# A change to a kernel

A Trainium2 kernel in Tile. Each change is traced through the code before it is run; then its result is given, and at the end why.

## The inputs

From the reference program:

~~~python
D_MODEL = 1024
BATCH = 1
SEQ = 1024
DEPTH = 2
CHUNK = 64
N_A_LAYERS = DEPTH // 2
N_B_LAYERS = DEPTH - N_A_LAYERS
RET_HEADS = 8
RET_QK_DIM = D_MODEL // RET_HEADS
RET_V_DIM = 2 * RET_QK_DIM
RET_QK_WIDTH = RET_HEADS * RET_QK_DIM
RET_WIDTH = RET_HEADS * RET_V_DIM
RET_IN_WIDTH = 2 * RET_QK_WIDTH + 2 * RET_WIDTH
DIFF_HEADS = 8
DIFF_HEAD_DIM = D_MODEL // (2 * DIFF_HEADS)
DIFF_V_DIM = 2 * DIFF_HEAD_DIM
DIFF_QK_WIDTH = DIFF_HEADS * 2 * DIFF_HEAD_DIM
DIFF_WIDTH = DIFF_HEADS * DIFF_V_DIM
DIFF_IN_WIDTH = DIFF_QK_WIDTH + DIFF_WIDTH
KV_WIDTH = DIFF_QK_WIDTH + DIFF_WIDTH
ROPE_THETA = 10000.0
Q_BLOCK = 128
EPS = 1e-6
kernel_name = "yoco_retention_diffattn_sandwich"
_drawn_inputs = setup_inputs
def setup_inputs(seed: int = 0) -> dict:
    key = jax.random.key(seed)
    ks = jax.random.split(key, 16)
    f32 = jnp.float32
    def nrm(k, shape, scale):
        return jax.random.normal(k, shape, f32) * scale
    return {
        "x": nrm(ks[0], (BATCH, SEQ, D_MODEL), 1.0),
        "pre_norm": 1.0 + nrm(ks[1], (DEPTH, D_MODEL), 0.02),
        "post_norm": 1.0 + nrm(ks[2], (DEPTH, D_MODEL), 0.02),
        "w_in_a": nrm(ks[3], (N_A_LAYERS, D_MODEL, RET_IN_WIDTH), D_MODEL ** -0.5),
        "w_out_a": nrm(ks[4], (N_A_LAYERS, RET_WIDTH, D_MODEL), RET_WIDTH ** -0.5),
        "kv_norm": 1.0 + nrm(ks[5], (D_MODEL,), 0.02),
        "w_kv": nrm(ks[6], (D_MODEL, KV_WIDTH), D_MODEL ** -0.5),
        "w_in_b": nrm(ks[7], (N_B_LAYERS, D_MODEL, DIFF_IN_WIDTH), D_MODEL ** -0.5),
        "lam_q1": nrm(ks[8], (N_B_LAYERS, DIFF_HEAD_DIM), 0.1),
        "lam_k1": nrm(ks[9], (N_B_LAYERS, DIFF_HEAD_DIM), 0.1),
        "lam_q2": nrm(ks[10], (N_B_LAYERS, DIFF_HEAD_DIM), 0.1),
        "lam_k2": nrm(ks[11], (N_B_LAYERS, DIFF_HEAD_DIM), 0.1),
        "sub_norm_b": 1.0 + nrm(ks[12], (N_B_LAYERS, DIFF_V_DIM), 0.02),
        "w_out_b": nrm(ks[13], (N_B_LAYERS, DIFF_WIDTH, D_MODEL), DIFF_WIDTH ** -0.5),
    }
def setup_inputs(seed=0):
    import zlib
    import numpy as np
    out = dict(_drawn_inputs(seed))
    spreads = {}
    factors = {'kv_norm': 3.019, 'lam_k1': 8.0, 'lam_q2': 8.0, 'sub_norm_b': 5.363}
    for name, (base, spread) in spreads.items():
        noise = np.random.default_rng([zlib.crc32(name.encode()), seed]).standard_normal(out[name].shape)
        drawn = base * np.exp(spread * noise) if base else spread * noise
        out[name] = __import__('jax').numpy.asarray(drawn.astype(out[name].dtype))
    for name, factor in factors.items():
        out[name] = (out[name] * factor).astype(out[name].dtype)
    return out
~~~

## The kernel

This version passes the check below.

~~~python
import math
from contextlib import ExitStack
from itertools import islice
import numpy as np
import concourse.bass as bass
import concourse.tile as tile
from concourse import mybir
from concourse._compat import with_exitstack
from concourse.masks import make_identity
F32 = mybir.dt.float32
F32R = mybir.dt.float32r
AF = mybir.ActivationFunctionType
ALU = mybir.AluOpType
AX = mybir.AxisListType
P = 128
D = 1024
S = 1024
NC = S // P
NS = D // P
H = 8
DV = 256
EPS = 1e-6
LAM_INIT = 0.8 - 0.6 * math.exp(-0.3 * 1)
NEG = -3.0e38
def f32(ap):
    return ap.bitcast(F32)
@with_exitstack
def yoco_kernel(ctx: ExitStack, tc: tile.TileContext, a: dict):
    nc = tc.nc
    const = ctx.enter_context(tc.tile_pool(name="const", bufs=1))
    sb = ctx.enter_context(tc.tile_pool(name="sb", bufs=1))
    dram = ctx.enter_context(tc.tile_pool(name="dram", bufs=1, space=bass.MemoryType.DRAM))
    psum = ctx.enter_context(tc.tile_pool(name="psum", bufs=1, space=bass.MemoryType.PSUM))
    ogd = dram.tile([S, 2 * D], F32, name="ogd")
    y0d = dram.tile([S, D], F32, name="y0d")
    x2d = dram.tile([S, D], F32, name="x2d")
    og2d = dram.tile([S, D], F32, name="og2d")
    gd = dram.tile([S, D], F32, name="gd")
    uid = iter(range(1 << 30))
    BUFS = {"x": 4, "w": 12, "wa": 4, "st": 4, "k": 6, "v": 3, "m": 48, "u": 3}
    def sbuf(tag, shape, dt, nm):
        return sb.tile(shape, dt, name=f"{nm}_{next(uid)}", tag=tag, bufs=BUFS[tag])
    def xt(shape, nm, dt=F32R):
        return sbuf("x", shape, dt, nm)
    def wt(shape, nm, dt=F32R):
        return sbuf("w", shape, dt, nm)
    def wta(shape, nm, dt=F32R):
        return sbuf("wa", shape, dt, nm)
    def st_(shape, nm):
        return sbuf("st", shape, F32, nm)
    def kt(shape, nm, dt=F32):
        return sbuf("k", shape, dt, nm)
    def sm(n):
        return sbuf("m", [P, n], F32, "m")
    PB = {"g": 2, "s2": 2, "s": 2}
    def ps(tag, n=512):
        return psum.tile([P, n], F32, name=f"p{tag}_{next(uid)}", tag=tag, bufs=PB[tag])
    gains = const.tile([P, 25], F32, name="gains")
    g_pre0, g_pre1, g_kv, g_sub = gains[:, 0:8], gains[:, 8:16], gains[:, 16:24], gains[:, 24:25]
    ident = const.tile([P, P], F32, name="ident")
    mhalf = const.tile([P, 4], F32, name="mhalf")
    rstd = const.tile([P, NC], F32, name="rstd")
    def split(hi, lo, src, scale=None):
        if scale is None:
            nc.scalar.activation(hi, src, AF.Copy)
            nc.vector.tensor_tensor(out=lo, in0=src, in1=f32(hi), op=ALU.subtract)
        else:
            nc.scalar.activation(hi, src, AF.Copy, scale=scale)
            nc.vector.scalar_tensor_tensor(
                out=lo, in0=src, scalar=scale, in1=f32(hi), op0=ALU.mult, op1=ALU.subtract
            )
    def mm3(out, ops, first=True, last=True):
        n = 3 * len(ops)
        i = 0
        for lh, ll, rh, rl in ops:
            for l, r in ((lh, rh), (lh, rl), (ll, rh)):
                nc.tensor.matmul(out, l, r, start=(first and i == 0), stop=(last and i == n - 1))
                i += 1
    def rsqrt(out, in_, mul, add, n=1):
        t = sm(n)
        nc.vector.tensor_scalar(out=t, in0=in_, scalar1=mul, scalar2=add, op0=ALU.mult, op1=ALU.add)
        nc.gpsimd.tensor_tensor(out=out, in0=t, in1=mhalf[:, 0:n], op=ALU.pow)
    tabA = const.tile([P, 2 * S], F32, name="tabA", tag="tab")
    cosA = tabA[:, 0 : NC * 64].rearrange("p (c d) -> p c d", c=NC)
    ssinA = tabA[:, NC * 64 : NC * 192].rearrange("p (c e d) -> p c e d", c=NC, e=2)
    mask = tabA[:, 1536:1664]
    avec, svec, s2vec = (tabA[:, o : o + NC * H].rearrange("p (c h) -> p c h", c=NC) for o in (1664, 1728, 1792))
    dvs = tabA[:, 1856 : 1856 + 2 * H].rearrange("p (a h) -> p a h", a=2)
    xT = [[xt([P, NS, 512], f"xT{th}{hl}") for hl in range(2)] for th in range(2)]
    def load_x(c, parts=1):
        th, o = c // 4, (c % 4) * P
        n = NS // parts
        st = st_([P, NS, P], "stx")
        for i in range(parts):
            sl = slice(i * n, (i + 1) * n)
            nc.sync.dma_start(st[:, sl], a["xT"][c, :, sl])
            split(xT[th][0][:, sl, o : o + P], xT[th][1][:, sl, o : o + P], st[:, sl])
    def stats_x(c):
        xr = st_([P, D], "xr")
        nc.sync.dma_start(xr, a["x"][c * P : (c + 1) * P, :])
        junk = kt([P, D], "junk")
        ssq = sm(1)
        nc.scalar.activation(junk, xr, AF.Square, accum_out=ssq)
        r = rstd[:, c : c + 1]
        rsqrt(r, ssq, 1.0 / D, EPS)
        nc.vector.tensor_scalar(out=avec[:, c, :], in0=dvs[:, 0, :], scalar1=r, scalar2=r, op0=ALU.mult, op1=ALU.mult)
        nc.vector.tensor_scalar(out=svec[:, c, :], in0=dvs[:, 1, :], scalar1=r, scalar2=None, op0=ALU.mult)
        nc.vector.tensor_tensor(out=s2vec[:, c, :], in0=svec[:, c, :], in1=svec[:, c, :], op=ALU.mult)
    def load_qkv(h, s, tiles):
        w = wt([P, 2, 512], f"wq{h}{s}")
        tiles.append(w)
        st = st_([P, 512], "stw")
        nc.sync.dma_start(st, a["wa"][h, s, :, 0:512])
        split(w[:, 0, :], w[:, 1, :], st, g_pre0[:, s : s + 1])
    def load_gate(h, s, tiles):
        if s % 4 == 0:
            w = wta([P, 4, 2, 256], f"wg{h}{s}")
            tiles += [w[:, i] for i in range(4)]
        st = st_([P, 2, 256], "stg")
        nc.sync.dma_start(st, a["wa"][h, s : s + 2, :, 512:768].rearrange("s p c -> p s c"))
        for i in range(2):
            split(tiles[s + i][:, 0], tiles[s + i][:, 1], st[:, i], g_pre0[:, s + i : s + i + 1])
    def load_wa(h):
        wq, wg = [], []
        for s in range(NS):
            load_qkv(h, s, wq)
            if s % 2 == 1:
                load_gate(h, s - 1, wg)
        return wq, wg
    nc.sync.dma_start(gains, a["gains"])
    load_x(0, parts=2)
    wq, wg = [], []
    load_qkv(0, 0, wq)
    load_qkv(0, 1, wq)
    load_x(1)
    for s in range(2, NS):
        load_qkv(0, s, wq)
    make_identity(nc, ident)
    nc.vector.memset(mhalf, -0.5)
    nc.sync.dma_start(dvs, a["dvs"])
    nc.sync.dma_start(cosA, a["cosA"])
    nc.sync.dma_start(ssinA, a["ssinA"])
    stats_x(0)
    for s in range(0, NS, 2):
        load_gate(0, s, wg)
    nc.sync.dma_start(mask, a["mask"])
    load_x(2)
    stats_x(1)
    w_next = (wq, wg)
    def xs(c, s):
        th, o = c // 4, (c % 4) * P
        return xT[th][0][:, s, o : o + P], xT[th][1][:, s, o : o + P]
    def gemm_qkv(pqs, wq, slabs):
        for s in slabs:
            for c, pq in pqs:
                mm3(pq, [(*xs(c, s), wq[s][:, 0, :], wq[s][:, 1, :])], s == 0, s == NS - 1)
    def rotate(u):
        c = u["c"]
        pq, pp, wg = u["pq"], u["pp"], u["wg"]
        a1 = kt([P, 1024], "a1")
        r1, r2 = kt([P, 1024], "r1", F32R), kt([P, 768], "r2", F32R)
        t1, t2, qk, og = (a1[:, i * 256 : i * 256 + 256] for i in range(4))
        u.update(qk=qk, qkT=t1, sc=t2[:, 0:P], og=og)
        u["v"] = r1[:, 0:512].rearrange("p (a d) -> p a d", a=2)
        u["us"] = r1[:, 512:1024].rearrange("p (a d) -> p a d", a=2)
        u["kk"], u["qq"], u["ss"] = (r2[:, i * 256 : i * 256 + 256].rearrange("p (a d) -> p a d", a=2) for i in range(3))
        q4 = pq[:, 0:256].rearrange("p (f e d) -> p f e d", f=2, e=2)
        o4 = lambda t: t.rearrange("p (e f d) -> p f e d", e=2, f=2)
        cb = cosA[:, c, :].unsqueeze(1).unsqueeze(1).to_broadcast([P, 2, 2, 64])
        snb = ssinA[:, c].unsqueeze(2).to_broadcast([P, 2, 2, 64])
        nc.vector.tensor_tensor(out=o4(t1), in0=q4, in1=cb, op=ALU.mult)
        nc.vector.tensor_tensor(out=o4(t2), in0=q4[:, ::-1], in1=snb, op=ALU.mult)
        nc.gpsimd.tensor_tensor(out=qk, in0=t1, in1=t2, op=ALU.add)
        split(u["v"][:, 0, :], u["v"][:, 1, :], pq[:, 256:512], avec[:, c, u["h"] : u["h"] + 1])
    def gate_and_transpose(u):
        c, qk, qkT = u["c"], u["qk"], u["qkT"]
        pgt = u["pp"][:, 0:256]
        mm3(pgt, [(*xs(c, s), u["wg"][s][:, 0, :], u["wg"][s][:, 1, :]) for s in range(NS)])
        pt = ps("s", 256)
        nc.tensor.transpose(pt[:, 0:P], qk[:, 0:P], ident)
        nc.tensor.transpose(pt[:, P:256], qk[:, P:256], ident)
        nc.scalar.activation(qkT, pt, AF.Copy)
        nc.scalar.activation(u["og"], pgt, AF.Silu, scale=rstd[:, c : c + 1])
        if c < NC - 1:
            kk = u["kk"]
            nc.scalar.activation(kk[:, 0, :], qk[:, P:256], AF.Copy)
            nc.gpsimd.tensor_tensor(out=kk[:, 1, :], in0=qk[:, P:256], in1=f32(kk[:, 0, :]), op=ALU.subtract)
        if c > 0:
            qq = u["qq"]
            nc.scalar.activation(qq[:, 0, :], qkT[:, 0:P], AF.Copy)
            nc.gpsimd.tensor_tensor(out=qq[:, 1, :], in0=qkT[:, 0:P], in1=f32(qq[:, 0, :]), op=ALU.subtract)
    def score(u):
        qkT, sc, ss = u["qkT"], u["sc"], u["ss"]
        pS = ps("s", P)
        nc.tensor.matmul(pS, qkT[:, P:256], qkT[:, 0:P], start=True, stop=True)
        nc.vector.tensor_tensor(out=sc, in0=pS, in1=mask, op=ALU.mult)
        nc.scalar.activation(ss[:, 0, :], sc, AF.Copy)
        nc.vector.tensor_tensor(out=ss[:, 1, :], in0=sc, in1=f32(ss[:, 0, :]), op=ALU.subtract)
    state = {}
    def combine(u):
        h, c = u["h"], u["c"]
        v, us, kk, qq, ss, og = (u[x] for x in ("v", "us", "kk", "qq", "ss", "og"))
        g128 = (1.0 - 2.0 ** (-5.0 - h)) ** P
        pU, pk = u["pp"][:, 512:768], u["pp"][:, 768:1024]
        U = state.get("U")
        ops = [(ss[:, 0, :], ss[:, 1, :], v[:, 0, :], v[:, 1, :])]
        if c > 0:
            nc.scalar.activation(us[:, 0, :], U, AF.Copy, scale=g128)
            nc.vector.scalar_tensor_tensor(
                out=us[:, 1, :], in0=U, scalar=g128, in1=f32(us[:, 0, :]), op0=ALU.mult, op1=ALU.subtract
            )
            ops.append((qq[:, 0, :], qq[:, 1, :], us[:, 0, :], us[:, 1, :]))
        mm3(pU, ops)
        if c < NC - 1:
            mm3(pk, [(kk[:, 0, :], kk[:, 1, :], v[:, 0, :], v[:, 1, :])])
            Un = sbuf("u", [P, 256], F32, "U")
            if c == 0:
                nc.vector.tensor_copy(Un, pk)
            else:
                nc.vector.scalar_tensor_tensor(out=Un, in0=U, scalar=g128, in1=pk, op0=ALU.mult, op1=ALU.add)
            state["U"] = Un
        st6, mv, r = sm(6), sm(2), sm(1)
        nc.vector.bn_stats(st6, pU)
        nc.vector.bn_aggr(mv, st6)
        rsqrt(r, mv[:, 1:2], s2vec[:, c, h : h + 1], EPS)
        nc.vector.scalar_tensor_tensor(out=og, in0=pU, scalar=mv[:, 0:1], in1=og, op0=ALU.subtract, op1=ALU.mult)
        nc.vector.tensor_scalar(
            out=og, in0=og, scalar1=r, scalar2=svec[:, c, h : h + 1], op0=ALU.mult, op1=ALU.mult
        )
        nc.sync.dma_start(ogd[c * P : (c + 1) * P, h * DV : (h + 1) * DV], og)
    prev = None
    early = [ps("g"), ps("g")]
    gemm_qkv(list(enumerate(early)), w_next[0], range(NS))
    for i in range(H * NC):
        h, c = divmod(i, NC)
        if c == 0:
            wq, wg = w_next
        u = {"h": h, "c": c, "wg": wg, "pp": ps("s2", 1024)}
        u["pq"] = early[i] if i < 2 else ps("g")
        if i >= 2:
            gemm_qkv([(c, u["pq"])], wq, range(0, NS // 2))
        if prev:
            score(prev)
        if i >= 2:
            gemm_qkv([(c, u["pq"])], wq, range(NS // 2, NS))
        rotate(u)
        if prev:
            combine(prev)
        gate_and_transpose(u)
        prev = u
        if h == 0 and c + 2 < NC:
            if c + 3 < NC:
                load_x(c + 3)
            stats_x(c + 2)
        if c == (1 if h else 5) and h + 1 < H:
            w_next = load_wa(h + 1)
    score(prev)
    combine(prev)
    def load_wo(src, f, gain, hi, lo):
        st = st_([P, D], "sto")
        nc.sync.dma_start(st, src[f * P : (f + 1) * P, :])
        split(hi, lo, st, gain)
        return hi, lo
    def transposed(dst_h, dst_l, src):
        for q in range(2):
            pt = ps("s2", 512)
            for j in range(4):
                f = q * 4 + j
                nc.tensor.transpose(pt[:, j * P : (j + 1) * P], src[:, f * P : (f + 1) * P], ident)
            pv = pt.rearrange("p (j q) -> p j q", j=4)
            split(dst_h[:, q * 4 : q * 4 + 4, :], dst_l[:, q * 4 : q * 4 + 4, :], pv)
    def run(steps, lags):
        for i in range(NC + max(lags)):
            for f, lag in zip(steps, lags):
                if 0 <= i - lag < NC:
                    f(i - lag)
    gp0 = const.tile([P, D], F32, name="gp0", tag="gp")
    nc.sync.dma_start(gp0, a["post"][0:1, :].to_broadcast([P, D]))
    xw = [xt([P, 4, D], f"xw{hl}") for hl in range(2)]
    wo0 = [load_wo(a["woa"], f, None, xw[0][:, f, :], xw[1][:, f, :]) for f in range(4)]
    def wo_pair():
        w = wta([P, 2, D], "wo")
        return w[:, 0], w[:, 1]
    wo0 += [load_wo(a["woa"], f, None, *wo_pair()) for f in range(4, 8)]
    wo1 = []
    x2T = []
    T = {}
    def prep(grp, t):
        og = st_([P, D], "og")
        nc.sync.dma_start(og, ogd[t * P : (t + 1) * P, grp * D : (grp + 1) * D])
        oh, ol = kt([P, NS, P], "oh", F32R), kt([P, NS, P], "ol", F32R)
        transposed(oh, ol, og)
        T[t] = [og, oh, ol]
    def gemm0(t):
        og, oh, ol = T.pop(t)
        y = kt([P, D], "y")
        for hf in range(2):
            py = ps("g")
            cs = slice(hf * 512, hf * 512 + 512)
            mm3(py, [(oh[:, f, :], ol[:, f, :], wo0[f][0][:, cs], wo0[f][1][:, cs]) for f in range(8)])
            nc.scalar.activation(y[:, cs], py, AF.Copy)
        nc.sync.dma_start(y0d[t * P : (t + 1) * P, :], y)
        f = 8 + t
        wo1.append(load_wo(a["woa"], f, None, *((wt([P, D], "woh"), wt([P, D], "wol")) if t < 6 else wo_pair())))
    def gemm1(t):
        ts_ = slice(t * P, (t + 1) * P)
        og, oh, ol = T[t]
        y = kt([P, D], "y")
        nc.sync.dma_start(y, y0d[ts_, :])
        xr = st_([P, D], "xr")
        nc.sync.dma_start(xr, a["x"][ts_, :])
        for hf in range(2):
            py = ps("g")
            cs = slice(hf * 512, hf * 512 + 512)
            mm3(py, [(oh[:, f, :], ol[:, f, :], wo1[f][0][:, cs], wo1[f][1][:, cs]) for f in range(8)])
            nc.vector.tensor_tensor(out=y[:, cs], in0=py, in1=y[:, cs], op=ALU.add)
        ssq, r = sm(1), sm(1)
        nc.scalar.activation(og, y, AF.Square, accum_out=ssq)
        rsqrt(r, ssq, 1.0 / D, EPS)
        nc.vector.scalar_tensor_tensor(out=y, in0=y, scalar=r, in1=gp0, op0=ALU.mult, op1=ALU.mult)
        nc.vector.tensor_tensor(out=xr, in0=y, in1=xr, op=ALU.add)
        nc.sync.dma_start(x2d[ts_, :], xr)
        ssq2, r2 = sm(1), sm(1)
        nc.scalar.activation(og, xr, AF.Square, accum_out=ssq2)
        rsqrt(r2, ssq2, 1.0 / D, EPS)
        nc.scalar.activation(y, xr, AF.Copy, scale=r2)
        T[t] = y
    def fin1(t):
        th, o = t // 4, (t % 4) * P
        if t % 4 == 0:
            x2T.append([xt([P, NS, 512], f"x2T{th}{hl}") for hl in range(2)])
        transposed(x2T[th][0][:, :, o : o + P], x2T[th][1][:, :, o : o + P], T.pop(t))
    run([lambda t: prep(0, t), gemm0], [0, 1])
    tabB = const.tile([P, 2 * S], F32, name="tabB", tag="tab")
    rot = tabB[:, 1024:1792].rearrange("p (a d) -> p a d", a=3)
    cosB = tabB[:, 0 : NC * 32].rearrange("p (c d) -> p c d", c=NC)
    ssinB = tabB[:, NC * 32 : NC * 96].rearrange("p (c e d) -> p c e d", c=NC, e=2)
    nc.sync.dma_start(cosB, a["cosB"])
    nc.sync.dma_start(ssinB, a["ssinB"])
    gp1 = const.tile([P, D], F32, name="gp1", tag="gp")
    nc.sync.dma_start(gp1, a["post"][1:2, :].to_broadcast([P, D]))
    nlam = const.tile([P, 1], F32, name="nlam")
    gsub = const.tile([P, 1], F32, name="gsub")
    gq = const.tile([P, NS], F32, name="gq")
    nc.vector.tensor_scalar(out=gq, in0=g_pre1, scalar1=0.125, scalar2=None, op0=ALU.mult)
    def lambdas():
        lam = st_([P, 256], "lam")
        nc.sync.dma_start(lam, a["lam"].to_broadcast([P, 256]))
        le = sm(2)
        lp = st_([P, 2, 64], "lp")
        lv = lam.rearrange("p (a b d) -> p a b d", a=2, b=2)
        nc.vector.tensor_tensor(out=lp, in0=lv[:, :, 0, :], in1=lv[:, :, 1, :], op=ALU.mult)
        nc.vector.tensor_reduce(out=le, in_=lp, axis=AX.X, op=ALU.add)
        nc.scalar.activation(le, le, AF.Exp)
        nc.vector.tensor_tensor(out=nlam, in0=le[:, 1:2], in1=le[:, 0:1], op=ALU.subtract)
        nc.vector.tensor_scalar(out=nlam, in0=nlam, scalar1=-LAM_INIT, scalar2=None, op0=ALU.add)
        nc.vector.tensor_scalar(out=gsub, in0=g_sub, scalar1=1.0 - LAM_INIT, scalar2=None, op0=ALU.mult)
    def load_gate_b(half, s, w):
        st = st_([P, 512], "stb")
        nc.sync.dma_start(st, a["wbg"][half, s])
        split(w[:, 0, :], w[:, 1, :], st, g_pre1[:, s : s + 1])
        return w
    def load_head(h, s):
        st = st_([P, 384], "stb")
        nc.sync.dma_start(st, a["wbh"][h, s])
        w = wt([P, 2, 384], f"wbh{h}{s}")
        split(w[:, 0, 0:P], w[:, 1, 0:P], st[:, 0:P], gq[:, s : s + 1])
        split(w[:, 0, P:], w[:, 1, P:], st[:, P:], g_kv[:, s : s + 1])
        return w
    def x2s(c, s):
        th, o = c // 4, (c % 4) * P
        return x2T[th][0][:, s, o : o + P], x2T[th][1][:, s, o : o + P]
    def gemm_piece(pq, w, c, s):
        mm3(pq, [(*x2s(c, s), w[s][:, 0, :], w[s][:, 1, :])], s == 0, s == NS - 1)
    w_next = []
    def slab(w, s):
        if w == 1:
            w_next.append(load_gate_b(1, s, wt([P, 2, 512], f"wbg1{s}")))
        elif w < 2 + H:
            w_next.append(load_head(w - 2, s))
    def ahead(w, c, s):
        if s == 0 and 1 <= c <= 4:
            slab(w, c - 1)
        if c == NC - 1 and s < 4:
            slab(w, 4 + s)
    def gate_unit(half, c):
        pq = ps("g")
        for s in range(NS):
            gemm_piece(pq, w_cur, c, s)
            ahead(half + 1, c, s)
        vg = kt([P, 512], "vg")
        nc.scalar.activation(vg, pq, AF.Silu)
        nc.sync.dma_start(gd[c * P : (c + 1) * P, half * 512 : half * 512 + 512], vg)
    for i in range(NC + 1):
        if i < NC:
            prep(1, i)
        if i > 0:
            gemm1(i - 1)
        if i > 1:
            fin1(i - 2)
        if i in (3, 5):
            wg2 = wta([P, 2, 2, 512], "wbg")
            w_next += [load_gate_b(0, i - 3 + k, wg2[:, k]) for k in range(2)]
    w_next += [load_gate_b(0, s, wt([P, 2, 512], f"wbg0{s}")) for s in range(4, NS)]
    w_cur, w_next = w_next, []
    gate_unit(0, 0)
    fin1(NC - 1)
    for u in range(1, 2 * NC):
        if u == NC:
            w_cur, w_next = w_next, []
        gate_unit(u // NC, u % NC)
    lambdas()
    groups = {}
    def group(h, c):
        key = (h, c // 4)
        if key not in groups:
            qk = wta([P, 2, 2, 512], f"qk{h}{c}")
            v = sbuf("v", [P, 4, P], F32, f"v{h}{c}")
            groups[key] = qk, v
        return groups[key]
    def rotate_b(h, c, pq):
        qk, v = group(h, c)
        r = rot
        x4 = pq[:, 0:256].rearrange("p (x e d) -> p x e d", x=4, e=2)
        o4 = lambda t: t.rearrange("p (x e d) -> p x e d", x=4, e=2)
        cb = cosB[:, c, :].unsqueeze(1).unsqueeze(1).to_broadcast([P, 4, 2, 32])
        snb = ssinB[:, c].unsqueeze(1).to_broadcast([P, 4, 2, 32])
        nc.vector.tensor_tensor(out=o4(r[:, 0]), in0=x4, in1=cb, op=ALU.mult)
        nc.vector.tensor_tensor(out=o4(r[:, 1]), in0=x4[:, :, ::-1], in1=snb, op=ALU.mult)
        nc.gpsimd.tensor_tensor(out=r[:, 2], in0=r[:, 0], in1=r[:, 1], op=ALU.add)
        nc.scalar.activation(v[:, c % 4], pq[:, 256:384], AF.Copy)
        return h, c, r
    def transpose_b(h, c, r):
        qk, v = group(h, c)
        o = (c % 4) * P
        pt = ps("s", 256)
        for i in range(2):
            nc.tensor.transpose(pt[:, i * P : (i + 1) * P], r[:, 2, i * P : (i + 1) * P], ident)
        pv = pt.rearrange("p (x k) -> p x k", x=2)
        split(qk[:, :, 0, o : o + P], qk[:, :, 1, o : o + P], pv)
    def scores(u):
        h, b, nk = u["h"], u["b"], u["nk"]
        q, qs = groups[h, b // 4][0][:, 0], slice(b % 4 * P, b % 4 * P + P)
        sc = [ps("s2", 1024) for t in range(2)]
        for c0 in range(0, nk, 512):
            n = min(512, nk - c0)
            k = groups[h, c0 // 512][0][:, 1]
            for i, (ql, kl) in enumerate(((0, 0), (0, 1), (1, 0))):
                for t in range(2):
                    rows = slice(t * 64, t * 64 + 64)
                    nc.tensor.matmul(
                        sc[t][:, c0 : c0 + n], q[rows, ql, qs], k[rows, kl, 0:n], start=(i == 0), stop=(i == 2)
                    )
        nm, s_ = sm(2), sm(2)
        pr = [kt([P, D], f"pr{t}") for t in range(2)]
        for t in range(2):
            nc.vector.memset(sc[t][0:64, nk - 64 : nk], NEG)
            nc.vector.tensor_reduce(out=nm[:, t : t + 1], in_=sc[t][:, :nk], axis=AX.X, op=ALU.max, negate=True)
            nc.scalar.activation(pr[t][:, :nk], sc[t][:, :nk], AF.Exp, bias=nm[:, t : t + 1], accum_out=s_[:, t : t + 1])
        rc, cf = sm(2), sm(1)
        nc.vector.reciprocal(rc, s_)
        nc.vector.tensor_scalar(out=cf, in0=s_[:, 0:1], scalar1=rc[:, 1:2], scalar2=nlam, op0=ALU.mult, op1=ALU.mult)
        w = pr[0][:, :nk]
        nc.vector.scalar_tensor_tensor(out=w, in0=pr[1][:, :nk], scalar=cf, in1=w, op0=ALU.mult, op1=ALU.add)
        u.update(w=w, rc=rc)
    def turn(u, i):
        w = u["w"]
        if i == 0:
            u["wT"] = kt([P, D], "wT")
        k0, k1 = i * 512, min(u["nk"], i * 512 + 512)
        if k0 >= k1:
            return
        pt = ps("s")
        for k in range(k0, k1, P):
            nc.tensor.transpose(pt[:, k - k0 : k - k0 + P], w[:, k : k + P], ident)
        nc.scalar.activation(u["wT"][:, k0:k1], pt[:, : k1 - k0], AF.Copy)
    valued = set()
    def values(u):
        h, b, wT, rc = u["h"], u["b"], u["wT"], u["rc"]
        valued.add((h, b))
        po = ps("s", P)
        for kb in range(b + 1):
            v = groups[h, kb // 4][1]
            nc.tensor.matmul(po, wT[:, kb * P : (kb + 1) * P], v[:, kb % 4], start=(kb == 0), stop=(kb == b))
        o = sbuf("u", [P, 2, P], F32, "o")
        sq, r = sm(1), sm(1)
        nc.scalar.activation(o[:, 0], po, AF.Copy, scale=rc[:, 0:1])
        nc.scalar.activation(o[:, 1], o[:, 0], AF.Square, accum_out=sq)
        rsqrt(r, sq, 1.0 / P, EPS)
        nc.gpsimd.tensor_tensor(out=o[:, 1], in0=o[:, 0], in1=r.to_broadcast([P, P]), op=ALU.mult)
        nc.sync.dma_start(og2d[b * P : (b + 1) * P, h * P : (h + 1) * P], o[:, 1])
    def attend(blocks):
        blocks = [{"h": h, "b": b, "nk": (b + 1) * P} for h, b in blocks]
        a_, b_ = None, None
        for u in blocks + [None, None]:
            pieces = []
            if u:
                pieces.append(lambda: scores(u))
            if a_:
                pieces.append(lambda: values(a_))
            if b_:
                pieces.append(lambda: turn(b_, 0))
                if b_["nk"] > 512:
                    pieces.append(lambda: turn(b_, 1))
            yield pieces
            a_, b_ = b_, u
    wob = {}
    def load_wob(f, hi, lo):
        wob[f] = load_wo(a["wob"], f, gsub, hi, lo)
    def out_prep(t):
        assert (H - 1, t) in valued
        ts_ = slice(t * P, (t + 1) * P)
        og, g = st_([P, D], "og"), st_([P, D], "g")
        nc.sync.dma_start(og, og2d[ts_, :])
        nc.sync.dma_start(g, gd[ts_, :])
        nc.vector.tensor_tensor(out=og, in0=og, in1=g, op=ALU.mult)
        oh, ol = (w.rearrange("p (f q) -> p f q", f=NS) for w in wo_pair())
        for q in range(2):
            pt = ps("s")
            for j in range(4):
                f = q * 4 + j
                nc.tensor.transpose(pt[:, j * P : (j + 1) * P], og[:, f * P : (f + 1) * P], ident)
            pv = pt.rearrange("p (j q) -> p j q", j=4)
            split(oh[:, q * 4 : q * 4 + 4, :], ol[:, q * 4 : q * 4 + 4, :], pv)
        T[t] = oh, ol
    def out_gemm(t):
        ts_ = slice(t * P, (t + 1) * P)
        oh, ol = T.pop(t)
        y = kt([P, D], "y")
        xr = st_([P, D], "xr")
        nc.sync.dma_start(xr, x2d[ts_, :])
        sq2, sq, r = sm(2), sm(1), sm(1)
        junk = spare
        for hf in range(2):
            cs = slice(hf * 512, hf * 512 + 512)
            py = ps("g")
            for f in range(8):
                mm3(py, [(oh[:, f, :], ol[:, f, :], wob[f][0][:, cs], wob[f][1][:, cs])], f == 0, f == 7)
                yield
            nc.scalar.activation(junk, py, AF.Square, accum_out=sq2[:, hf : hf + 1])
            nc.vector.tensor_tensor(out=y[:, cs], in0=py, in1=gp1[:, cs], op=ALU.mult)
        nc.vector.tensor_tensor(out=sq, in0=sq2[:, 0:1], in1=sq2[:, 1:2], op=ALU.add)
        rsqrt(r, sq, 1.0 / D, EPS)
        for hf in range(2):
            cs = slice(hf * 512, hf * 512 + 512)
            nc.vector.scalar_tensor_tensor(out=y[:, cs], in0=y[:, cs], scalar=r, in1=xr[:, cs], op0=ALU.mult, op1=ALU.add)
            nc.sync.dma_start(a["out"][ts_, cs], y[:, cs])
    def outs():
        for t in range(NC):
            if t + 1 < NC:
                out_prep(t + 1)
            yield from out_gemm(t)
    LAG = 2
    att = attend([(h, b) for h in range(H) for b in range(NC)])
    prev = None
    for i in range(H * NC):
        h, c = divmod(i, NC)
        if c == 0:
            w_cur, w_next = w_next, []
        pieces = next(att) if i >= LAG else []
        pq = ps("g", 384)
        for s in range(NS):
            gemm_piece(pq, w_cur, c, s)
            ahead(h + 3, c, s)
            if s == 4 and prev:
                transpose_b(*prev)
            if s % 2 == 1 and s // 2 < len(pieces):
                pieces[s // 2]()
        prev = rotate_b(h, c, pq)
        if h == H - 1:
            if c == 4:
                xw = [xt([P, 4, D], f"wob{hl}") for hl in range(2)]
            if 1 <= c <= 2:
                load_wob(c + 3, wt([P, D], "wobh"), wt([P, D], "wobl"))
            elif c >= 4:
                load_wob(c - 4, xw[0][:, c - 4], xw[1][:, c - 4])
    transpose_b(*prev)
    for f in range(6, 8):
        load_wob(f, wt([P, D], "wobh"), wt([P, D], "wobl"))
    spare = xt([P, 512], "spare", F32)
    out_prep(0)
    og_ = outs()
    for step in att:
        for p in step:
            p()
            for _ in range(3):
                next(og_, None)
    for _ in og_:
        pass
def _constants():
    f = np.float32
    tok = np.arange(S, dtype=f)
    def table(half):
        inv = np.power(f(10000.0), -np.arange(half, dtype=f) / f(half))
        ang = tok[:, None] * inv[None, :]
        return np.cos(ang), np.sin(ang)
    c, s = table(64)
    cosA = np.ascontiguousarray(c.reshape(NC, P, 64).transpose(1, 0, 2))
    s = s.reshape(NC, P, 64).transpose(1, 0, 2)
    ssinA = np.ascontiguousarray(np.stack([-s, s], axis=2))
    c, s = table(32)
    cosB = np.ascontiguousarray(c.reshape(NC, P, 32).transpose(1, 0, 2))
    s = s.reshape(NC, P, 32).transpose(1, 0, 2)
    ssinB = np.ascontiguousarray(np.stack([-s, s], axis=2))
    lg = np.log1p(-np.exp2(-5.0 - np.arange(H)))
    pos = np.arange(P)[:, None] + 1.0
    dvs = np.stack([np.exp(-pos * lg[None, :]) * P**-0.5, np.exp(pos * lg[None, :])], axis=1)
    mask = (np.arange(P)[None, :] >= np.arange(P)[:, None]).astype(f)
    return {
        "cosA": cosA.astype(f),
        "ssinA": ssinA.astype(f),
        "cosB": cosB.astype(f),
        "ssinB": ssinB.astype(f),
        "dvs": np.ascontiguousarray(dvs).astype(f),
        "mask": mask,
    }
def _layout(i):
    x = np.asarray(i["x"])[0]
    xT = x.reshape(NC, P, NS, P).transpose(0, 3, 2, 1)
    w = np.asarray(i["w_in_a"])[0]
    q = w[:, 0:1024].reshape(D, H, 2, 64)
    k = w[:, 1024:2048].reshape(D, H, 2, 64)
    qk = np.stack([q, k], axis=3)
    v = w[:, 2048:4096].reshape(D, H, DV)
    g = w[:, 4096:6144].reshape(D, H, DV)
    wa = np.concatenate([qk.reshape(D, H, 256), v, g], axis=2)
    wa = wa.reshape(NS, P, H, 768).transpose(2, 0, 1, 3)
    wi = np.asarray(i["w_in_b"])[0]
    wkv = np.asarray(i["w_kv"])
    wbg = wi[:, 1024:].reshape(NS, P, 2, 512).transpose(2, 0, 1, 3)
    cols = [wi[:, :1024], wkv[:, :1024], wkv[:, 1024:]]
    wbh = np.stack([m.reshape(NS, P, H, P) for m in cols], axis=3).transpose(2, 0, 1, 3, 4).reshape(H, NS, P, 384)
    pre = np.asarray(i["pre_norm"])
    cols = [pre[0].reshape(NS, P).T, pre[1].reshape(NS, P).T, np.asarray(i["kv_norm"]).reshape(NS, P).T]
    cols.append(np.asarray(i["sub_norm_b"]).reshape(P, 1))
    lam = [np.asarray(i[k]).reshape(1, 64) for k in ("lam_q1", "lam_k1", "lam_q2", "lam_k2")]
    return {
        "x": x,
        "xT": xT,
        "wa": wa,
        "woa": np.asarray(i["w_out_a"])[0],
        "wbg": wbg,
        "wbh": wbh,
        "wob": np.asarray(i["w_out_b"])[0],
        "gains": np.concatenate(cols, axis=1),
        "post": np.asarray(i["post_norm"]),
        "lam": np.concatenate(lam, axis=1),
    }
def kernel(**inputs):
    import concourse.bacc as bacc
    from concourse.bass_utils import run_bass_kernel_spmd
    host = {**_layout(inputs), **_constants()}
    nc = bacc.Bacc("TRN2", target_bir_lowering=False, num_devices=1)
    arrays, aps = {}, {}
    for name, v in host.items():
        v = np.ascontiguousarray(v)
        arrays[f"in_{name}"] = v
        aps[name] = nc.dram_tensor(f"in_{name}", v.shape, mybir.dt.from_np(v.dtype), kind="ExternalInput").ap()
    aps["out"] = nc.dram_tensor("out_0", (S, D), F32, kind="ExternalOutput").ap()
    with tile.TileContext(nc) as tc:
        yoco_kernel(tc, aps)
    r = run_bass_kernel_spmd(nc, [arrays], core_ids=[0])
    return np.asarray(r.results[0]["out_0"]).reshape(1, S, D)
~~~

## The check

Each version is built for the chip and then run in the instruction-level simulator with its race detector on. The run must end, and the outputs must be finite and agree with the reference within bounds. A version can fail by a data race, a semaphore race, a deadlock, NaN or inf, wrong values, a read of memory that it has not written, or a refusal by the build. The simulator fills memory that was never written with NaN and refuses most reads of bytes that still belong to an earlier tile. Tile gives a tile its slot at its first write; tiles of one tag take their slots in the order in which the code first writes them, while other ready work may be reordered; a deadlock over slots is found when the kernel is built.

## Change 1, to the kernel above

~~~diff
--- before.py
+++ after.py
@@ -36,6 +36,7 @@
     x2d = dram.tile([S, D], F32, name="x2d")
     og2d = dram.tile([S, D], F32, name="og2d")
     gd = dram.tile([S, D], F32, name="gd")
+    gad = dram.tile([S, 2 * D], F32, name="gad")
     uid = iter(range(1 << 30))
     BUFS = {"x": 4, "w": 12, "wa": 4, "st": 4, "k": 6, "v": 3, "m": 48, "u": 3}
     def sbuf(tag, shape, dt, nm):
@@ -110,26 +111,20 @@
         w = wt([P, 2, 512], f"wq{h}{s}")
         tiles.append(w)
         st = st_([P, 512], "stw")
-        nc.sync.dma_start(st, a["wa"][h, s, :, 0:512])
+        nc.sync.dma_start(st, a["wa"][h, s])
         split(w[:, 0, :], w[:, 1, :], st, g_pre0[:, s : s + 1])
-    def load_gate(h, s, tiles):
-        if s % 4 == 0:
-            w = wta([P, 4, 2, 256], f"wg{h}{s}")
-            tiles += [w[:, i] for i in range(4)]
-        st = st_([P, 2, 256], "stg")
-        nc.sync.dma_start(st, a["wa"][h, s : s + 2, :, 512:768].rearrange("s p c -> p s c"))
+    wg = {}
+    def load_gate(p, j):
+        w = wta([P, 2, 2, 512], f"wg{p}{j}")
+        st = st_([P, 2, 512], "stg")
+        nc.sync.dma_start(st, a["wg"][p, 2 * j : 2 * j + 2].rearrange("s p c -> p s c"))
         for i in range(2):
-            split(tiles[s + i][:, 0], tiles[s + i][:, 1], st[:, i], g_pre0[:, s + i : s + i + 1])
-    def load_wa(h):
-        wq, wg = [], []
-        for s in range(NS):
-            load_qkv(h, s, wq)
-            if s % 2 == 1:
-                load_gate(h, s - 1, wg)
-        return wq, wg
+            s = 2 * j + i
+            split(w[:, i, 0], w[:, i, 1], st[:, i], g_pre0[:, s : s + 1])
+            wg[p, s] = w[:, i]
     nc.sync.dma_start(gains, a["gains"])
     load_x(0, parts=2)
-    wq, wg = [], []
+    wq = []
     load_qkv(0, 0, wq)
     load_qkv(0, 1, wq)
     load_x(1)
@@ -141,12 +136,12 @@
     nc.sync.dma_start(cosA, a["cosA"])
     nc.sync.dma_start(ssinA, a["ssinA"])
     stats_x(0)
-    for s in range(0, NS, 2):
-        load_gate(0, s, wg)
-    nc.sync.dma_start(mask, a["mask"])
     load_x(2)
     stats_x(1)
-    w_next = (wq, wg)
+    nc.sync.dma_start(mask, a["mask"])
+    for j in range(4):
+        load_gate(0, j)
+    w_next = []
     def xs(c, s):
         th, o = c // 4, (c % 4) * P
         return xT[th][0][:, s, o : o + P], xT[th][1][:, s, o : o + P]
@@ -156,7 +151,7 @@
                 mm3(pq, [(*xs(c, s), wq[s][:, 0, :], wq[s][:, 1, :])], s == 0, s == NS - 1)
     def rotate(u):
         c = u["c"]
-        pq, pp, wg = u["pq"], u["pp"], u["wg"]
+        pq = u["pq"]
         a1 = kt([P, 1024], "a1")
         r1, r2 = kt([P, 1024], "r1", F32R), kt([P, 768], "r2", F32R)
         t1, t2, qk, og = (a1[:, i * 256 : i * 256 + 256] for i in range(4))
@@ -172,15 +167,18 @@
         nc.vector.tensor_tensor(out=o4(t2), in0=q4[:, ::-1], in1=snb, op=ALU.mult)
         nc.gpsimd.tensor_tensor(out=qk, in0=t1, in1=t2, op=ALU.add)
         split(u["v"][:, 0, :], u["v"][:, 1, :], pq[:, 256:512], avec[:, c, u["h"] : u["h"] + 1])
-    def gate_and_transpose(u):
+    def gate(p, c):
+        pg = ps("s2")
+        mm3(pg, [(*xs(c, s), wg[p, s][:, 0, :], wg[p, s][:, 1, :]) for s in range(NS)])
+        sg = sbuf("v", [P, 512], F32, "sg")
+        nc.scalar.activation(sg, pg, AF.Silu, scale=rstd[:, c : c + 1])
+        nc.sync.dma_start(gad[c * P : (c + 1) * P, p * 512 : (p + 1) * 512], sg)
+    def transpose_qk(u):
         c, qk, qkT = u["c"], u["qk"], u["qkT"]
-        pgt = u["pp"][:, 0:256]
-        mm3(pgt, [(*xs(c, s), u["wg"][s][:, 0, :], u["wg"][s][:, 1, :]) for s in range(NS)])
         pt = ps("s", 256)
+        nc.tensor.transpose(pt[:, P:256], qk[:, P:256], ident)
         nc.tensor.transpose(pt[:, 0:P], qk[:, 0:P], ident)
-        nc.tensor.transpose(pt[:, P:256], qk[:, P:256], ident)
         nc.scalar.activation(qkT, pt, AF.Copy)
-        nc.scalar.activation(u["og"], pgt, AF.Silu, scale=rstd[:, c : c + 1])
         if c < NC - 1:
             kk = u["kk"]
             nc.scalar.activation(kk[:, 0, :], qk[:, P:256], AF.Copy)
@@ -201,7 +199,8 @@
         h, c = u["h"], u["c"]
         v, us, kk, qq, ss, og = (u[x] for x in ("v", "us", "kk", "qq", "ss", "og"))
         g128 = (1.0 - 2.0 ** (-5.0 - h)) ** P
-        pU, pk = u["pp"][:, 512:768], u["pp"][:, 768:1024]
+        pp = ps("s2")
+        pU, pk = pp[:, 0:256], pp[:, 256:512]
         U = state.get("U")
         ops = [(ss[:, 0, :], ss[:, 1, :], v[:, 0, :], v[:, 1, :])]
         if c > 0:
@@ -223,44 +222,58 @@
         nc.vector.bn_stats(st6, pU)
         nc.vector.bn_aggr(mv, st6)
         rsqrt(r, mv[:, 1:2], s2vec[:, c, h : h + 1], EPS)
-        nc.vector.scalar_tensor_tensor(out=og, in0=pU, scalar=mv[:, 0:1], in1=og, op0=ALU.subtract, op1=ALU.mult)
-        nc.vector.tensor_scalar(
-            out=og, in0=og, scalar1=r, scalar2=svec[:, c, h : h + 1], op0=ALU.mult, op1=ALU.mult
-        )
+        nc.vector.tensor_scalar(out=r, in0=r, scalar1=svec[:, c, h : h + 1], scalar2=None, op0=ALU.mult)
+        nc.vector.tensor_scalar(out=og, in0=pU, scalar1=mv[:, 0:1], scalar2=r, op0=ALU.subtract, op1=ALU.mult)
         nc.sync.dma_start(ogd[c * P : (c + 1) * P, h * DV : (h + 1) * DV], og)
-    prev = None
-    early = [ps("g"), ps("g")]
-    gemm_qkv(list(enumerate(early)), w_next[0], range(NS))
-    for i in range(H * NC):
-        h, c = divmod(i, NC)
-        if c == 0:
-            wq, wg = w_next
-        u = {"h": h, "c": c, "wg": wg, "pp": ps("s2", 1024)}
-        u["pq"] = early[i] if i < 2 else ps("g")
-        if i >= 2:
-            gemm_qkv([(c, u["pq"])], wq, range(0, NS // 2))
-        if prev:
-            score(prev)
-        if i >= 2:
-            gemm_qkv([(c, u["pq"])], wq, range(NS // 2, NS))
-        rotate(u)
-        if prev:
-            combine(prev)
-        gate_and_transpose(u)
-        prev = u
-        if h == 0 and c + 2 < NC:
-            if c + 3 < NC:
-                load_x(c + 3)
-            stats_x(c + 2)
-        if c == (1 if h else 5) and h + 1 < H:
-            w_next = load_wa(h + 1)
-    score(prev)
-    combine(prev)
     def load_wo(src, f, gain, hi, lo):
         st = st_([P, D], "sto")
         nc.sync.dma_start(st, src[f * P : (f + 1) * P, :])
         split(hi, lo, st, gain)
         return hi, lo
+    def wo_pair():
+        w = wta([P, 2, D], "wo")
+        return w[:, 0], w[:, 1]
+    gates = {(c + 2 if p == 0 else 2 * NC * p + c): (p, c) for p in range(H // 2) for c in range(NC)}
+    late = {2 * NC * p - 5 + j: (p, j) for p in range(1, H // 2) for j in range(4)}
+    early = [ps("g"), ps("g")]
+    gemm_qkv(list(enumerate(early)), wq, range(NS))
+    waiting = []
+    for i in range(2):
+        u = {"h": 0, "c": i, "pq": early[i]}
+        rotate(u)
+        waiting.append(u)
+    for i in range(2, H * NC):
+        h, c = divmod(i, NC)
+        if c == 0:
+            wq, w_next = w_next, []
+        u = {"h": h, "c": c, "pq": ps("g")}
+        parts = [f for w in waiting for f in ((transpose_qk, w), (score, w))]
+        at = {2: 0, 4: 1} if len(parts) == 2 else {1: 0, 3: 1, 5: 2, 7: 3}
+        for s in range(NS):
+            gemm_qkv([(c, u["pq"])], wq, [s])
+            if s in at:
+                f, w = parts[at[s]]
+                f(w)
+        for w in waiting[:-1]:
+            combine(w)
+        rotate(u)
+        combine(waiting[-1])
+        waiting = [u]
+        if i in gates:
+            gate(*gates[i])
+        if i in late:
+            load_gate(*late[i])
+        if h == 0 and c + 1 < NC:
+            load_x(c + 1)
+            stats_x(c)
+        if c == (1 if h else 5) and h + 1 < H:
+            w_next = []
+            for s in range(NS):
+                load_qkv(h + 1, s, w_next)
+        if i == H * NC - 4:
+            wo0 = [load_wo(a["woa"], f, None, *wo_pair()) for f in range(4)]
+    for f in (transpose_qk, score, combine):
+        f(u)
     def transposed(dst_h, dst_l, src):
         for q in range(2):
             pt = ps("s2", 512)
@@ -277,17 +290,18 @@
     gp0 = const.tile([P, D], F32, name="gp0", tag="gp")
     nc.sync.dma_start(gp0, a["post"][0:1, :].to_broadcast([P, D]))
     xw = [xt([P, 4, D], f"xw{hl}") for hl in range(2)]
-    wo0 = [load_wo(a["woa"], f, None, xw[0][:, f, :], xw[1][:, f, :]) for f in range(4)]
-    def wo_pair():
-        w = wta([P, 2, D], "wo")
-        return w[:, 0], w[:, 1]
-    wo0 += [load_wo(a["woa"], f, None, *wo_pair()) for f in range(4, 8)]
+    wo0 += [load_wo(a["woa"], f, None, xw[0][:, f - 4, :], xw[1][:, f - 4, :]) for f in range(4, 8)]
     wo1 = []
     x2T = []
     T = {}
     def prep(grp, t):
         og = st_([P, D], "og")
         nc.sync.dma_start(og, ogd[t * P : (t + 1) * P, grp * D : (grp + 1) * D])
+        for hf in range(2):
+            g = sbuf("v", [P, 512], F32, "g")
+            cs = slice(hf * 512, hf * 512 + 512)
+            nc.sync.dma_start(g, gad[t * P : (t + 1) * P, grp * D + hf * 512 : grp * D + hf * 512 + 512])
+            nc.vector.tensor_tensor(out=og[:, cs], in0=og[:, cs], in1=g, op=ALU.mult)
         oh, ol = kt([P, NS, P], "oh", F32R), kt([P, NS, P], "ol", F32R)
         transposed(oh, ol, og)
         T[t] = [og, oh, ol]
@@ -622,9 +636,9 @@
     k = w[:, 1024:2048].reshape(D, H, 2, 64)
     qk = np.stack([q, k], axis=3)
     v = w[:, 2048:4096].reshape(D, H, DV)
-    g = w[:, 4096:6144].reshape(D, H, DV)
-    wa = np.concatenate([qk.reshape(D, H, 256), v, g], axis=2)
-    wa = wa.reshape(NS, P, H, 768).transpose(2, 0, 1, 3)
+    wa = np.concatenate([qk.reshape(D, H, 256), v], axis=2)
+    wa = wa.reshape(NS, P, H, 512).transpose(2, 0, 1, 3)
+    wg = w[:, 4096:6144].reshape(NS, P, H // 2, 512).transpose(2, 0, 1, 3)
     wi = np.asarray(i["w_in_b"])[0]
     wkv = np.asarray(i["w_kv"])
     wbg = wi[:, 1024:].reshape(NS, P, 2, 512).transpose(2, 0, 1, 3)
@@ -638,6 +652,7 @@
         "x": x,
         "xT": xT,
         "wa": wa,
+        "wg": wg,
         "woa": np.asarray(i["w_out_a"])[0],
         "wbg": wbg,
         "wbh": wbh,
~~~

### Trace

1. Hunks in order.
 - Hunk 1: new DRAM tile `gad`, [1024, 2048].
 - Hunk 2: `load_qkv` reads a 512-wide `wa`. `load_gate(p, j)` fills tag `wa` [P,2,2,512] through one `st` tile. `load_wa` is removed.
 - Hunk 3: preamble order changes. All four `load_gate(0, j)` move after `stats_x(1)`.
 - Hunks 4-5: `gate(p, c)` uses tags `s2`, `v` and `gad`. `transpose_qk` swaps its two transposes.
 - Hunk 6: `combine` takes its own `ps("s2")`, with pU and pk as two halves of one bank.
 - Hunk 7: the tail of `combine` folds svec into r, and the main loop is rewritten from i=2 with new places for `load_x`, `stats_x` and the gates. `wo0` moves to i=60.
 - Hunk 8: `wo0[4:8]` now lie in `xw`; `prep` multiplies by `gad`.
 - Hunks 9-10: host layout of `wa` and `wg`.

2. Host shapes. `wa` is [8, 8, 128, 512], so `a["wa"][h, s]` is [128, 512], matching `stw`. `wg` is [4, 8, 128, 512]; `a["wg"][p, 2*j : 2*j+2]` rearranged is [128, 2, 512], matching `stg`. Gate columns p*512 onward are heads 2p and 2p+1, the same order as `ogd` columns h*256. Layout agrees.

3. Space. A `wa` slot stays 8 KiB (2·2·512·4 against 4·2·256·4), `stg` is 4 KiB like `[P, D]`, and `sg`/`g` are 2 KiB like the existing `v` tile. No tag grows. PSUM: g 2 banks, s2 still 2×2 banks because of later 1024-wide tiles, s 2 banks; 8 in all.

4. Does `start` on pk spoil pU in the shared bank? The Trainium skill's PSUM page says the flag clears written-bits over the bank and not data. `mm3(pU, ops)` issues all its matmuls before `mm3(pk, ...)` starts, and matmuls complete in program order, so no later pU matmul needs those bits. DVE reads of pU against PE writes of pk lie in one tile and are ordered by Tile. Closed by the order of the two `mm3` lines.

5. Gate slots. `load_gate(0, 0..3)` fill the four `wa` slots; gate(0, c) runs at i=2..9. `late` for p=1 is i=11..14, for p=2 27..30, for p=3 43..46; gates run at 16..23, 32..39 and 48..55. `wo0` takes the four slots at i=60. Each reload comes after the previous pair's last reader, so this rotation is sound.

6. Tag `k`, 6 slots. Two early `rotate` calls take 3 + 3. At i=2, `combine(w)` for unit 0 precedes `rotate(u)`, so unit 2 reuses its three; `combine(waiting[-1])` ends unit 1 before the `junk` of `stats_x`. No cycle on this tag.

7. Which chunks get `stats_x`, and when? Preamble: 0 and 1. Loop, `if h == 0 and c + 1 < NC: load_x(c + 1); stats_x(c)`: i=2 gives load 3 and stats 2; i=4 gives load 5 and stats 4; i=6 gives load 7 and stats 6; at i=7 the test 8 < 8 is false. So `stats_x(7)` is never called.

8. Moreover `rotate(u)` at i=2 reads `avec[:, 2, 0:1]` as the scale of the v split, while `stats_x(2)` stands after it in the same trip. Does another line write those bytes? `avec` is tabA columns 1664..1727; `cosA`, `ssinA`, `mask` (1536..1663) and `dvs` (1856..1871) miss them. Tile keeps the read ahead of the later write in code order, so it meets unwritten bytes, which the simulator holds as NaN. The same holds at h=0 for c=3..6, and chunk 7 is unwritten throughout. That is a certain fault if the kernel reaches the simulator.

9. Does it get that far? Moving `load_x` also moves it relative to `load_qkv`. Before, `load_x(7)` was issued at c=4 and `stats_x(7)` at c=5, both ahead of `load_wa(1)` at c=5. Now at i=5 the code issues `load_x(6)`, `stats_x(5)`, then `load_qkv(1, 0..7)`; only at i=6 comes `load_x(7)`.

10. Tag `w`, 12 slots. Head 0 holds 8 through `wq[0..7]`. Head 1 slabs 0..3 take the remaining four. Slab 4's first write, the ACT write in `split(w[:, 0, :], ...)`, needs one of head 0's slots. The last reader of head 0's `wq[0]` is `gemm_qkv([(c, u["pq"])], wq, [s])` at i=7, c=7, and all eight head-0 slabs are read in that trip.

11. Tag `st`, 4 slots. Head 1's `stw` 0..3 are released once split into the four free w tiles. `stw` for slabs 4, 5, 6 and 7 are then first written by their DMAs and fill all four st slots. Each is released only after its `split` has read it, and each split waits for a head-0 w slot. The next `st` tile in code order is `stx` of `load_x(7)`, which therefore waits for slab 4's `stw`.

12. Can gemm c=7 run without it? `xs(7, s)` reads `xT[1][hl][:, s, 384:512]`, written only by `load_x(7)`'s split from that `stx`. The ring is: `stx`(7) waits for `stw`(1,4) release, that for the w slot of `wq[0]`, that for gemm c=7, that for `stx`(7). Could `stx`(7) be written earlier by reordering? No: tiles of one tag get their first writes in code order, and `stx`(7) stands behind `stw`(1,7).

13. Later heads: for h≥1 the loads stand at c=1 with the same wait for c=7, but chunks are resident. `late` `stg` tiles at i=11..14 queue behind head 2's `stw`, which clear after i=15, before gate(1,0) at i=16. No second ring there.

14. Remaining places. `tensor_scalar` with `scalar1=mv`, `scalar2=r` takes two fp32 [P,1] scalars and one PSUM input, legal on VectorE. `prep` reads `gad` columns that `gate` wrote for all p 0..3 and c 0..7 under the same indices. Sound.

15. Weighing. Two faults are certain by the code: unwritten `avec` (and chunk 7 statistics), met only in simulation, and the slot cycle between `st`, `w` and chunk 7. A deadlock over slots is found when the kernel is built, so it should come first. The forecast is deadlock, with a read of unwritten scales behind it.

Verdict before the run: it deadlocks (chance of passing: 2 in 100).

### Result

The version deadlocked.

~~~text
DeadlockException: Deadlock detected!
Tile tabB_6673 (needed by I-6674, InstDMACopy from kernel.py::352) is waiting for a slot of tag 'tab' of pool 'const' (bufs=1); all of that tag's slots are held by tabA_76.
Tile gp1_6676 (needed by I-6677, InstDMACopy from kernel.py::355) is waiting for a slot of tag 'gp' of pool 'const' (bufs=1); all of that tag's slots are held by gp0_5983.
Tile wq14_139_769 (needed by I-772, InstActivation from kernel.py::69) is waiting for a slot of tag 'w' of pool 'sb' (bufs=12); all of that tag's slots are held by wq00_5_89, wq01_7_94, wq02_10_103, wq03_12_108, wq04_14_113, wq05_16_118, wq06_18_123, wq07_20_128, wq10_131_749, wq11_133_754, wq12_135_759, wq13_137_764.
Tile stx_161_888 (needed by I-889, InstDMACopy from kernel.py::97) is waiting for a slot of tag 'st' of pool 'sb' (bufs=4); all of that tag's slots are held by stw_140_770, stw_142_775, stw_144_780, stw_146_785.
If the tiles on a line above must be live at the same time, raise bufs= for their tag or give some of them another tag.
  line 675, in kernel: with tile.TileContext(nc) as tc:
~~~

## Trying a fix

Steps 9 to 12 found this ring: `wq14_139_769` waits for `w`, and `stx_161_888`, chunk 7's, for the four `st` slots of `stw_140_770` to `stw_146_785`. The repair restores the old lead, which also supplies the statistics missing in steps 7 and 8.

~~~diff
--- before.py
+++ after.py
@@ -240,4 +240,6 @@
     waiting = []
     for i in range(2):
+        load_x(i + 3)
+        stats_x(i + 2)
         u = {"h": 0, "c": i, "pq": early[i]}
         rotate(u)
@@ -264,7 +266,8 @@
         if i in late:
             load_gate(*late[i])
-        if h == 0 and c + 1 < NC:
-            load_x(c + 1)
-            stats_x(c)
+        if h == 0 and c + 2 < NC:
+            if c + 3 < NC:
+                load_x(c + 3)
+            stats_x(c + 2)
         if c == (1 if h else 5) and h + 1 < H:
             w_next = []
~~~

Chunks 3 and 4 load beside units 0 and 1; trips 2 to 4 load 5 to 7, and `stats_x(7)` at trip 5 precedes head 1's `load_qkv`. No `st` tile that c=7 needs then queues behind a blocked `stw`, and each `rotate` finds its `avec`. The new risk is tag `k`: `junk` of chunk 3 stands between two rotates, yet frees itself, so six slots suffice. A fault hidden in the new gate path remains possible, but none shows in its indices. Chance of passing: 88 in 100.

The patched version passed the check.

The pass confirms that the ring and the missing statistics are cured; the patched version was not run on a chip. The two hunks together were tested once, so neither is proven alone. What is given up is the change's later loading of chunks 3 to 7 and its later statistics of chunks 2 to 6: the loop lines are again as before the change. For the ring alone, moving head 1's `load_qkv` behind `load_x(7)` would, by the code, also do; that was not run.

## Why change 1 failed

One rule decides the build failure. First writes within one tag keep code order, as printed with the check, so a prefetch that waits for weight slots must not fill the staging tag ahead of a load that the freeing reader needs. Before the change, `load_x(c + 3)` issued chunk 7 at c=4, ahead of `load_wa(1)`.

The second fault, which the build never reached, rests on another rule: a read takes what was written before it in code order. The old `stats_x(c + 2)` ran two chunks ahead of `rotate`.

On a chip. The build stops while the instructions are being ordered, so no program exists and nothing reaches a chip.

The trace in hindsight. Steps 9 to 12 decided the build failure. The second fault, in steps 7 and 8, stands in the failing code; it was not run, because the build stopped first. The patched version does not have it: `stats_x(2)` and `stats_x(3)` run beside the two early units, and the loop's `stats_x(c + 2)` covers chunks 4 to 7. Step 13's finding of no second ring in later heads is borne out by the pass, since those lines are unchanged.

To carry over. When a change moves a load past a prefetch that shares its staging tag, count how many prefetch tiles can stall waiting for weight slots. If they fill the staging tag, check whether the reader that frees those weight slots needs the moved load.
